# A change to a kernel

A Trainium2 kernel in Tile for eight cores. Each change is traced through the code before it is run; then its result is given, and at the end why.

## The inputs

From the reference program:

~~~python
D_MODEL = 1024
BATCH = 1
SEQ = 1024
DEPTH = 1
DEC_BATCH = 1
DEC_SEQ = 256
PAST_LEN = 128
N_FGROUPS = 4
FGROUP_DIM = 64
F_WIDTH = N_FGROUPS * FGROUP_DIM
N_HEADS = 6
QK_NOPE_DIM = 128
QK_ROPE_DIM = 64
V_HEAD_DIM = 128
QK_HEAD_DIM = QK_NOPE_DIM + QK_ROPE_DIM
Q_LORA_RANK = 384
KV_LORA_RANK = 256
ATTN_WIDTH = N_HEADS * V_HEAD_DIM
MIX_WIDTH = F_WIDTH + ATTN_WIDTH
IN_WIDTH = F_WIDTH + Q_LORA_RANK + KV_LORA_RANK + QK_ROPE_DIM
D_FF = ((8 * D_MODEL // 3 + 255) // 256) * 256
ROPE_THETA = 10000.0
EPS = 1e-6
Q_BLOCK = 128
SM_SCALE = 1.0 / math.sqrt(QK_HEAD_DIM)
kernel_name = "fnet_mla_parallel_encoder"
_drawn_inputs = setup_float32
def setup_float32(seed: int = 0) -> dict:
    key = jax.random.key(0)
    ks = jax.random.split(key, 16)
    f32 = jnp.float32
    def w(k, shape, fan_in):
        return jax.random.normal(k, shape, f32) * (fan_in ** -0.5)
    def gain(k, shape):
        return 1.0 + 0.02 * jax.random.normal(k, shape, f32)
    return {
        "x_prompt": jax.random.normal(ks[0], (BATCH, SEQ, D_MODEL), f32),
        "x_sample": jax.random.normal(ks[1], (DEC_BATCH, DEC_SEQ, D_MODEL), f32),
        "norm_mix_g": gain(ks[2], (DEPTH, D_MODEL)),
        "w_in": w(ks[3], (DEPTH, D_MODEL, IN_WIDTH), D_MODEL),
        "q_norm_g": gain(ks[4], (DEPTH, Q_LORA_RANK)),
        "w_q_up": w(ks[5], (DEPTH, Q_LORA_RANK, N_HEADS * QK_HEAD_DIM), Q_LORA_RANK),
        "kv_norm_g": gain(ks[6], (DEPTH, KV_LORA_RANK)),
        "w_kv_up": w(ks[7], (DEPTH, KV_LORA_RANK, N_HEADS * (QK_NOPE_DIM + V_HEAD_DIM)), KV_LORA_RANK),
        "w_out": w(ks[8], (DEPTH, MIX_WIDTH, D_MODEL), MIX_WIDTH),
        "norm_ffn_g": gain(ks[9], (DEPTH, D_MODEL)),
        "w_gate": w(ks[10], (DEPTH, D_MODEL, D_FF), D_MODEL),
        "w_up": w(ks[11], (DEPTH, D_MODEL, D_FF), D_MODEL),
        "w_down": w(ks[12], (DEPTH, D_FF, D_MODEL), D_FF),
        "final_norm_g": gain(ks[13], (D_MODEL,)),
    }
def setup_float32(seed=0):
    import zlib
    import numpy as np
    out = dict(_drawn_inputs(seed))
    spreads = {}
    factors = {'norm_mix_g': 6.766,
     'q_norm_g': 8.0,
     'kv_norm_g': 8.0,
     'norm_ffn_g': 4.049,
     'final_norm_g': 2.742}
    for name, (base, spread) in spreads.items():
        noise = np.random.default_rng([zlib.crc32(name.encode()), seed]).standard_normal(out[name].shape)
        drawn = base * np.exp(spread * noise) if base else spread * noise
        out[name] = __import__('jax').numpy.asarray(drawn.astype(out[name].dtype))
    for name, factor in factors.items():
        out[name] = (out[name] * factor).astype(out[name].dtype)
    return out
def setup_inputs():
    return {k: jnp.asarray(v).astype(jnp.bfloat16) for k, v in setup_float32(0).items()}
~~~

## The kernel

This version passes the check below.

~~~python
import math
from contextlib import ExitStack
import numpy as np
import concourse.libnrt as L
from concourse import bass, mybir
BF = mybir.dt.bfloat16
FH = mybir.dt.float16
F32 = mybir.dt.float32
AF = mybir.ActivationFunctionType
ALU = mybir.AluOpType
AX = mybir.AxisListType
EPS = 1e-6
SCALE = 1.0 / math.sqrt(192.0)
ALL = [list(range(8))]
def input_shard_spec():
    eight = ("core_a", "core_b", "hbm")
    return {
        "x_prompt": (None, eight, None),
        "x_sample": (None, eight, None),
        "w_gate": (None, None, "hbm"),
        "w_up": (None, None, "hbm"),
        "w_down": (None, "hbm", None),
    }
def _tables():
    inv = 1.0 / (10000.0 ** (np.arange(0, 64, 2, dtype=np.float64) / 64.0))
    rope = np.zeros((8, 128, 2, 160), np.float32)
    for r in range(8):
        pos = np.concatenate([r * 128 + np.arange(128), r * 32 + np.arange(32)])
        ang = inv[np.arange(128) % 32][:, None] * pos[None, :]
        rope[r, :, 0] = np.cos(ang)
        sgn = np.where(np.arange(128) % 64 < 32, -1.0, 1.0)[:, None]
        rope[r, :, 1] = np.sin(ang) * sgn
    dp = np.zeros((8, 128, 8, 2, 128), np.float16)
    ds = np.zeros((8, 128, 2, 2, 32), np.float16)
    n = np.arange(8)[None, :] * 128 + np.arange(128)[:, None]
    p = np.arange(128)
    ns = (p // 16 * 32)[:, None] + np.arange(2)[None, :] * 16 + (p % 16)[:, None]
    for r in range(8):
        s = r * 128 + np.arange(128)
        a = 2 * np.pi * ((n[:, :, None] * s) % 1024) / 1024.0
        dp[r, :, :, 0] = np.cos(a) / 32.0
        dp[r, :, :, 1] = np.sin(a) / 32.0
        s = r * 32 + np.arange(32)
        a = 2 * np.pi * ((ns[:, :, None] * s) % 256) / 256.0
        ds[r, :, :, 0] = np.cos(a) / 16.0
        ds[r, :, :, 1] = np.sin(a) / 16.0
    seq = np.concatenate([dp.reshape(8, 128, 2048), ds.reshape(8, 128, 128)], axis=2)
    m = np.arange(64)
    a = 2 * np.pi * ((m[:, None] * m[None, :]) % 64) / 64.0
    cst = np.zeros((128, 3, 128), np.float16)
    cst[:, 0] = np.eye(128)
    for g in range(2):
        cst[g * 64:g * 64 + 64, 1, g * 64:g * 64 + 64] = np.cos(a) / 8.0
        cst[g * 64:g * 64 + 64, 2, g * 64:g * 64 + 64] = -np.sin(a) / 8.0
    return rope.reshape(8 * 128, 320), seq.reshape(8 * 128, 2176), cst.reshape(128, 384)
def kernel(tc, ins, outs):
    nc = tc.nc
    rope_np, seq_np, cst_np = _tables()
    rope_d = nc.inline_tensor(rope_np, name="rope_tab")
    seq_d = nc.inline_tensor(seq_np, name="seq_tab")
    cst_d = nc.inline_tensor(cst_np, name="cst_tab")
    mm = nc.tensor.matmul
    NB = 11
    NA = 6
    def kp(ap):
        return ap.rearrange("(k p) c -> p k c", p=128)
    with ExitStack() as es:
        P = es.enter_context(tc.sbuf_pool(name="cst", bufs=1))
        WK = es.enter_context(tc.sbuf_pool(name="wk", bufs=2))
        PB = es.enter_context(tc.psum_pool(name="psb", bufs=2))
        PS = es.enter_context(tc.psum_pool(name="ps", bufs=4))
        kv_guard = tc.sbuf_pool(name="kv", bufs=1, side="right", reuse_waits="tile")
        KV = kv_guard.__enter__()
        e_guard = tc.sbuf_pool(name="early", bufs=1, side="left", reuse_waits="tile")
        E = e_guard.__enter__()
        def bank(shape):
            t = PS.tile([128, 512], F32, tag="ps", name="ps")
            n = int(np.prod(shape))
            if len(shape) == 1:
                return t[:, 0:n]
            if len(shape) == 2:
                return t[:, 0:n].rearrange("p (a b) -> p a b", b=shape[1])
            return t[:, 0:n].rearrange("p (a b c) -> p a b c", b=shape[1], c=shape[2])
        def big():
            return PB.tile([128, 1024], F32, tag="big", name="big")
        def after(inst, gate, sync=True):
            tc.add_manual_dep(inst.ins, gate.ins.name, mybir.DependencyInfo(
                mybir.DependencyClass.Sync if sync else mybir.DependencyClass.NoSync, mybir.DependencyReason.DATA),
                reason="order of the DMA queue")
        KA = KV.tile([128, 8, 4, 128], FH, name="KA")
        KB = KV.tile([128, 8, 3, 128], FH, name="KB")
        KS = KV.tile([128, 8, 7, 32], FH, name="KS")
        VA = KV.tile([128, 8, 384], FH, name="VA")
        VB = KV.tile([128, 8, 640], FH, name="VB")
        VS = KV.tile([128, 2, 1024], FH, name="VS")
        hall = P.tile([128, 2, 8, 160], FH, name="hall")
        drP = P.tile([128, 1024], BF, name="drP")
        drS = P.tile([128, 256], BF, name="drS")
        goP = P.tile([128, 8, 1024], BF, name="goP")
        goS = P.tile([128, 8, 256], BF, name="goS")
        cc = es.enter_context(tc.collective(
            replica_groups=ALL,
            shared_outs=[KA[:], KB[:], KS[:], VA[:], VB[:], VS[:], hall[:, 1, :, :], drP[:], drS[:], goP[:], goS[:]],
            sems=12))
        sKA, sKB, sKS, sVA, sVB, sVS, sHP, sHS, sDP, sDS, sGP, sGS = cc.sems
        nc.scalar.preload_act_table_set("natural_log_exp_and_others")
        pid = nc.sync.partition_id()
        xP = P.tile([128, 1024], BF, name="xP")
        xS = P.tile([128, 1024], BF, name="xS")
        w_in = E.tile([128, 8, 960], BF, name="w_in")
        w_q = E.tile([128, 3, 1152], BF, name="w_q")
        w_kv = E.tile([128, 2, 1536], BF, name="w_kv")
        w_out = P.tile([128, 8, 1024], BF, name="w_out")
        rope = E.tile([128, 2, 160], F32, name="rope")
        seq = E.tile([128, 2176], FH, name="seq")
        cst = P.tile([128, 3, 128], FH, name="cst")
        grow = E.tile([21, 128], BF, name="grow")
        gfin = P.tile([128, 1024], BF, name="gfin")
        wguA = P.tile([128, 2, 8, NA * 128], BF, name="wguA")
        nc.vector.memset(xS[:], 0.0)
        wi = kp(ins["w_in"][0, :, :])
        nc.sync.dma_start(out=xP[:], in_=ins["x_prompt"][0, :, :])
        nc.sync.dma_start(out=xS[0:32, :], in_=ins["x_sample"][0, :, :])
        nc.scalar.dma_start(out=cst[:], in_=cst_d[:, :].rearrange("p (a b) -> p a b", a=3))
        nc.scalar.dma_start(out=grow[0:8, :], in_=ins["norm_mix_g"][0, :].rearrange("(k p) -> k p", p=128))
        nc.sync.dma_start(out=w_in[:, :, 640:960], in_=wi[:, :, 640:960])
        nc.scalar.dma_start(out=grow[8:11, :], in_=ins["q_norm_g"][0, :].rearrange("(k p) -> k p", p=128))
        nc.scalar.dma_start(out=grow[11:13, :], in_=ins["kv_norm_g"][0, :].rearrange("(k p) -> k p", p=128))
        nc.scalar.dma_start(out=grow[13:21, :], in_=ins["norm_ffn_g"][0, :].rearrange("(k p) -> k p", p=128))
        nc.sync.dma_start(out=rope[:], in_=rope_d[bass.ds(pid * 128, 128), :].rearrange("p (a b) -> p a b", a=2))
        nc.sync.dma_start(out=w_kv[:], in_=kp(ins["w_kv_up"][0, :, :]))
        nc.sync.dma_start(out=w_in[:, :, 256:640], in_=wi[:, :, 256:640])
        nc.sync.dma_start(out=w_q[:], in_=kp(ins["w_q_up"][0, :, :]))
        ones = P.tile([128, 3, 128], BF, name="ones")
        nc.vector.memset(ones[:, 0, :], 1.0 / 256.0)
        nc.vector.memset(ones[:, 1, :], 1.0 / 128.0)
        nc.vector.memset(ones[:, 2, :], 1.0 / 1024.0)
        epst = P.tile([128, 4], F32, name="epst")
        nc.vector.memset(epst[:, 0:1], EPS)
        nc.vector.memset(epst[:, 1:2], 3.0 * EPS)
        nc.vector.memset(epst[:, 2:3], -0.5)
        nc.vector.memset(epst[:, 3:4], math.log(SCALE))
        ss = P.tile([128, 2], F32, name="ss")
        nc.vector.memset(ss[:], 1.0)
        ident = cst[:, 0, :]
        identb = P.tile([128, 128], BF, name="identb")
        nc.vector.tensor_copy(identb[:], ident)
        pair = P.tile([128, 128], F32, name="pair")
        def rstd(out, in_, e=0, log_scale=False):
            m = in_.shape[0]
            nc.scalar.activation(out, in_, AF.Ln, bias=epst[0:m, e:e + 1])
            if log_scale:
                nc.scalar.activation(out, out, AF.Exp, scale=-0.5, bias=epst[0:m, 3:4])
            else:
                nc.scalar.activation(out, out, AF.Exp, scale=-0.5)
        xnP = E.tile([128, 1024], FH, name="xnP")
        xnS = E.tile([128, 1024], FH, name="xnS")
        junk = P.tile([128, 1024], BF, name="junk")
        junkS = E.tile([32, 1024], BF, name="junkS")
        rsx = P.tile([128, 2], F32, name="rsx")
        nc.scalar.activation(junk[:], xP[:], AF.Square, scale=1.0 / 32.0, accum_out=ss[:, 0:1])
        nc.vector.scalar_tensor_tensor(junkS[:], xS[0:32, :], 1.0 / 1024.0, xS[0:32, :], op0=ALU.mult, op1=ALU.mult,
                                       accum_out=ss[0:32, 1:2])
        rstd(rsx[:], ss[:])
        nc.vector.tensor_scalar(xnP[:], xP[:], rsx[:, 0:1], None, op0=ALU.mult)
        nc.vector.tensor_scalar(xnS[:], xS[:], rsx[:, 1:2], None, op0=ALU.mult)
        gT = P.tile([128, 21], F32, name="gT")
        gps = bank([21])
        mm(gps, lhsT=grow[:, :], rhs=identb[0:21, 0:21], start=True, stop=True)
        nc.vector.tensor_copy(gT[:], gps)
        nc.vector.tensor_scalar(gT[:, 8:11], gT[:, 8:11], math.sqrt(3.0), None, op0=ALU.mult)
        xnT = E.tile([128, 8, 160], FH, name="xnT")
        for k0 in range(0, 8, 2):
            ps = bank([2, 160])
            for j in range(2):
                k = k0 + j
                mm(ps[:, j, 0:128], lhsT=xnP[:, k * 128:k * 128 + 128], rhs=ident, start=True, stop=True)
                mm(ps[:, j, 128:160], lhsT=xnS[:, k * 128:k * 128 + 128], rhs=ident[:, 0:32], start=True, stop=True)
            if k0 % 4 == 0:
                nc.vector.tensor_tensor(xnT[:, k0:k0 + 2, :], ps, gT[:, k0:k0 + 2].unsqueeze(2).broadcast_to([128, 2, 160]),
                                        op=ALU.mult)
            else:
                for j in range(2):
                    k = k0 + j
                    nc.scalar.activation(xnT[:, k, :], ps[:, j, :], AF.Copy, scale=gT[:, k:k + 1])
        KAo = E.tile([128, 4, 128], FH, name="KAo")
        KBo = E.tile([128, 3, 128], FH, name="KBo")
        KSo = E.tile([128, 7, 32], FH, name="KSo")
        VAo = E.tile([128, 384], FH, name="VAo")
        VBo = E.tile([128, 640], FH, name="VBo")
        VSo = E.tile([32, 1024], FH, name="VSo")
        ckvg = E.tile([128, 2, 160], FH, name="ckvg")
        sqkv = E.tile([128, 2, 160], BF, name="sqkv")
        for b in range(2):
            ps = bank([160])
            for k in range(8):
                mm(ps, lhsT=w_in[:, k, 640 + b * 128:768 + b * 128], rhs=xnT[:, k, :], start=k == 0, stop=k == 7)
            nc.scalar.activation(sqkv[:, b, :], ps, AF.Square)
            nc.vector.tensor_scalar(ckvg[:, b, :], ps, gT[:, 11 + b:12 + b], None, op0=ALU.mult)
        ps = bank([160])
        for b in range(2):
            mm(ps, lhsT=ones[:, 0, :], rhs=sqkv[:, b, :], start=b == 0, stop=b == 1)
        rkv = E.tile([128, 160], F32, name="rkv")
        rstd(rkv[:], ps)
        def rope_mm(ps, w, k0, k1, cols, rhs):
            for k in range(k0, k1):
                for e in range(2):
                    mm(ps[e * 64:e * 64 + 64, 0, :], lhsT=w[:, k, cols[e]:cols[e] + 64], rhs=rhs[:, k, :],
                       start=k == k0, stop=k == k1 - 1, tile_position=(0, e * 64))
            for k in range(k0, k1):
                for e in range(4):
                    c = cols[e // 2] + 32 * (1 - e % 2)
                    mm(ps[e * 32:e * 32 + 32, 1, :], lhsT=w[:, k, c:c + 32], rhs=rhs[:, k, :],
                       start=k == k0, stop=k == k1 - 1, tile_position=(0, e * 32))
        ps = bank([2, 160])
        rope_mm(ps, w_in, 0, 8, (896, 896), xnT)
        rt = WK.tile([128, 2, 160], F32, name="rt", tag="rt")
        nc.vector.tensor_tensor(rt[:], ps, rope[:], op=ALU.mult)
        nc.vector.tensor_tensor(KAo[:, 3, :], rt[:, 0, 0:128], rt[:, 1, 0:128], op=ALU.add)
        nc.vector.tensor_tensor(KSo[:, 6, :], rt[:, 0, 128:160], rt[:, 1, 128:160], op=ALU.add)
        def khead(g, dst):
            ps = bank([3, 160])
            for j in range(3):
                c = (g * 3 + j) * 256
                for b in range(2):
                    mm(ps[:, j, :], lhsT=w_kv[:, b, c:c + 128], rhs=ckvg[:, b, :], start=b == 0, stop=b == 1)
            nc.vector.tensor_tensor(dst[:, 0:3, :], ps[:, :, 0:128], rkv[:, 0:128].unsqueeze(1).broadcast_to([128, 3, 128]),
                                    op=ALU.mult)
            nc.vector.tensor_tensor(KSo[:, 3 * g:3 * g + 3, :], ps[:, :, 128:160],
                                    rkv[:, 128:160].unsqueeze(1).broadcast_to([128, 3, 32]), op=ALU.mult)
        def bcast(dst, src, sem, pat="R p f -> S p R f", **kw):
            cc.remote_dma_broadcast_einops(dst, src, remote_sem=sem, repeat=pat, **kw)
            return cc.last_trigger
        khead(0, KAo)
        bcast(KA[:].rearrange("p r a b -> p r (a b)"), KAo[:].rearrange("p a b -> p (a b)"), sKA)
        psr = bank([2])
        for b in range(2):
            mm(psr[:, 0:1], lhsT=sqkv[:, b, 0:128], rhs=ones[:, 0, 0:1], start=b == 0, stop=b == 1)
        for b in range(2):
            mm(psr[0:32, 1:2], lhsT=sqkv[:, b, 128:160], rhs=ones[:, 0, 0:1], start=b == 0, stop=b == 1)
        rkt = E.tile([128, 2], F32, name="rkt")
        rstd(rkt[:, 0:1], psr[:, 0:1])
        rstd(rkt[0:32, 1:2], psr[0:32, 1:2])
        wv = w_kv[:].rearrange("p k (h t c) -> p k h t c", h=6, t=2)
        def vhead(g, M, t0, dst, col):
            ps = bank([3, 128])
            for b in range(2):
                mm(ps[0:M], lhsT=ckvg[:, b, t0:t0 + M], rhs=wv[:, b, 3 * g:3 * g + 3, 1, :], start=b == 0, stop=b == 1)
            nc.scalar.activation(dst.rearrange("p (a b) -> p a b", a=3), ps[0:M], AF.Copy, scale=rkt[0:M, col:col + 1])
        vhead(0, 128, 0, VAo[:], 0)
        tva = bcast(VA[:], VAo[:], sVA)
        gate = P.tile([1, 4], F32, name="gate")
        g1 = nc.gpsimd.memset(gate[:, 0:1], 0.0)
        after(g1, tva, sync=False)
        dw = nc.sync.dma_start(out=w_in[:, :, 0:256], in_=wi[:, :, 0:256])
        after(dw, g1)
        khead(1, KBo)
        bcast(KB[:].rearrange("p r a b -> p r (a b)"), KBo[:].rearrange("p a b -> p (a b)"), sKB)
        bcast(KS[:].rearrange("p r a b -> p r (a b)"), KSo[:].rearrange("p a b -> p (a b)"), sKS)
        vhead(1, 128, 0, VBo[:, 0:384], 0)
        for g in range(2):
            vhead(g, 32, 128, VSo[:, 384 * g:384 * g + 384], 1)
        cqg = E.tile([128, 3, 160], FH, name="cqg")
        sqq = E.tile([128, 3, 160], BF, name="sqq")
        for b in range(3):
            ps = bank([160])
            for k in range(8):
                mm(ps, lhsT=w_in[:, k, 256 + b * 128:384 + b * 128], rhs=xnT[:, k, :], start=k == 0, stop=k == 7)
            nc.scalar.activation(sqq[:, b, :], ps, AF.Square)
            nc.vector.tensor_scalar(cqg[:, b, :], ps, gT[:, 8 + b:9 + b], None, op0=ALU.mult)
        ps = bank([160])
        for b in range(3):
            mm(ps, lhsT=ones[:, 1, :], rhs=sqq[:, b, :], start=b == 0, stop=b == 2)
        rq = E.tile([128, 160], F32, name="rq")
        rstd(rq[:], ps, 1, log_scale=True)
        csq = E.tile([128, 2, 160], F32, name="csq")
        nc.vector.tensor_tensor(csq[:], rope[:], rq[:].unsqueeze(1).broadcast_to([128, 2, 160]), op=ALU.mult)
        qT = P.tile([128, 6, 160], FH, name="qT")
        qrz = P.tile([128, 6, 160], FH, name="qrz")
        nc.gpsimd.memset(qrz[:], 0.0)
        for g in range(2):
            ps = bank([3, 160])
            for j in range(3):
                h = 3 * g + j
                for b in range(3):
                    mm(ps[:, j, :], lhsT=w_q[:, b, h * 192:h * 192 + 128], rhs=cqg[:, b, :], start=b == 0, stop=b == 2)
            nc.vector.tensor_tensor(qT[:, 3 * g:3 * g + 3, :], ps, rq[:].unsqueeze(1).broadcast_to([128, 3, 160]), op=ALU.mult)
        for j in range(3):
            ps = bank([2, 160])
            rope_mm(ps, w_q, 0, 3, (j * 384 + 128, j * 384 + 320), cqg)
            rt = WK.tile([128, 2, 160], F32, name="rt", tag="rt")
            nc.vector.tensor_tensor(rt[:], ps, csq[:], op=ALU.mult)
            for e in range(2):
                q = slice(e * 64, e * 64 + 64)
                nc.vector.tensor_tensor(qrz[q, 2 * j + e, :], rt[q, 0, :], rt[q, 1, :], op=ALU.add)
        cc.wait_inc(sKA, 16, acquire=[KA[:]])
        cc.wait_inc(sVA, 16, acquire=[VA[:]])
        for (M, t0, dst) in ((128, 0, VBo[:, 384:640]), (32, 128, VSo[:, 768:1024])):
            ps = bank([256])
            for k in range(8):
                mm(ps[0:M], lhsT=xnT[:, k, t0:t0 + M], rhs=w_in[:, k, 0:256], start=k == 0, stop=k == 7)
            nc.scalar.activation(dst, ps[0:M], AF.Copy)
        bcast(VB[:], VBo[:], sVB)
        tvs = bcast(VS[:], VSo[:], sVS, "R (t p) f -> S (R p) t f", sizes={"t": 2})
        g2 = nc.gpsimd.memset(gate[:, 1:2], 0.0)
        after(g2, tvs, sync=False)
        cc.wait_inc(sKB, 16, acquire=[KB[:]])
        cc.wait_inc(sKS, 16, acquire=[KS[:]])
        cc.wait_inc(sVB, 16, acquire=[VB[:]])
        cc.wait_inc(sVS, 16, acquire=[VS[:]])
        nc.vector.memset(goP[:], 0.0)
        nc.vector.memset(goS[:], 0.0)
        nc.vector.memset(pair[:], 0.0)
        for a in range(4):
            for b in range(4):
                nc.vector.tensor_copy(pair[a * 32:a * 32 + 32, b * 32:b * 32 + 32], cst[a * 32:a * 32 + 32, 0, a * 32:a * 32 + 32])
        def load(out, in_):
            d = nc.sync.dma_start(out=out, in_=in_)
            after(d, g2)
        load(seq[:], seq_d[bass.ds(pid * 128, 128), :])
        for c in range(2):
            load(w_out[:, :, c * 512:c * 512 + 512], kp(ins["w_out"][0, :, :])[:, :, c * 512:c * 512 + 512])
        wg = kp(ins["w_gate"][0, :, :])
        wu = kp(ins["w_up"][0, :, :])
        wd = kp(ins["w_down"][0, :, :])
        for b in range(0, NA, 2):
            for v, w in enumerate((wg, wu)):
                load(wguA[:, v, :, b * 128:b * 128 + 256], w[:, :, b * 128:b * 128 + 256])
        mixT = P.tile([128, 8, 160], FH, name="mixT")
        def prompt_head(h):
            K = KA if h < 3 else KB
            S = big()
            for c in range(2):
                sl = S[:, c * 512:c * 512 + 512]
                mm(sl, lhsT=qT[:, h, 0:128], rhs=K[:, 4 * c:4 * c + 4, h % 3, :], start=True, stop=False)
                mm(sl, lhsT=qrz[:, h, 0:128], rhs=KA[:, 4 * c:4 * c + 4, 3, :], start=False, stop=True)
            mx = WK.tile([128, 4], F32, name="mx", tag="mx")
            nc.vector.reduce_max(mx[:, 0:1], S[:], axis=AX.X, negate=True)
            Pt = WK.tile([128, 1024], FH, name="Pt", tag="Pt")
            nc.scalar.activation(Pt[:], S[:], AF.Exp, bias=mx[:, 0:1], accum_out=mx[:, 2:3])
            nc.vector.reciprocal(mx[:, 3:4], mx[:, 2:3])
            dg = WK.tile([128, 128], FH, name="dg", tag="dg")
            nc.vector.tensor_scalar(dg[:], ident, mx[:, 3:4], None, op0=ALU.mult)
            PT = WK.tile([128, 8, 128], FH, name="PT", tag="PT")
            for c in range(2):
                ps = bank([4, 128])
                for j in range(4):
                    r = 4 * c + j
                    mm(ps[:, j, :], lhsT=Pt[:, r * 128:r * 128 + 128], rhs=dg[:], start=True, stop=True)
                if c == 0:
                    nc.scalar.activation(PT[:, 0:4, :], ps, AF.Copy)
                else:
                    nc.vector.tensor_copy(PT[:, 4:8, :], ps)
            ps = bank([128])
            for r in range(8):
                v = VA[:, r, h * 128:h * 128 + 128] if h < 3 else VB[:, r, h * 128 - 384:h * 128 - 256]
                mm(ps, lhsT=v, rhs=PT[:, r, :], start=r == 0, stop=r == 7)
            nc.scalar.activation(mixT[:, 2 + h, 0:128], ps, AF.Copy)
        def sample_heads(g, nh):
            M = nh * 32
            ps = bank([256])
            for e in range(nh):
                h = g * 4 + e
                sl = ps[e * 32:e * 32 + 32, :]
                mm(sl, lhsT=qT[:, h, 128:160], rhs=KS[:, :, h, :], start=True, stop=False, tile_position=(0, e * 32))
                mm(sl, lhsT=qrz[:, h, 128:160], rhs=KS[:, :, 6, :], start=False, stop=True, tile_position=(0, e * 32))
            mx = WK.tile([128, 4], F32, name="mx", tag="mx")
            Pt = WK.tile([128, 2, 8, 16], FH, name="Pts", tag="Pts")
            if M < 128:
                nc.vector.memset(mx[:], 1.0)
                nc.vector.memset(Pt[:], 0.0)
            nc.vector.reduce_max(mx[0:M, 0:1], ps[0:M], axis=AX.X, negate=True)
            nc.scalar.activation(Pt[0:M].rearrange("p t r i -> p r t i"), ps[0:M].rearrange("p (r t i) -> p r t i", r=8, t=2),
                                 AF.Exp, bias=mx[0:M, 0:1], accum_out=mx[0:M, 2:3])
            nc.vector.reciprocal(mx[:, 3:4], mx[:, 2:3])
            dg = WK.tile([128, 128], FH, name="dg", tag="dg")
            nc.vector.tensor_scalar(dg[:], ident, mx[:, 3:4], None, op0=ALU.mult)
            PT = WK.tile([128, 2, 128], FH, name="PTs", tag="PTs")
            ps2 = bank([2, 128])
            for t in range(2):
                mm(ps2[:, t, :], lhsT=Pt[:, t, :, :].rearrange("p r i -> p (r i)"), rhs=dg[:], start=True, stop=True)
            nc.vector.tensor_copy(PT[:], ps2)
            ps3 = bank([4, 32])
            for e in range(nh):
                h = g * 4 + e
                for t in range(2):
                    mm(ps3[:, e, :], lhsT=VS[:, t, h * 128:h * 128 + 128], rhs=PT[:, t, e * 32:e * 32 + 32],
                       start=t == 0, stop=t == 1)
            nc.vector.tensor_copy(mixT[:, 2 + 4 * g:2 + 4 * g + nh, 128:160], ps3[:, 0:nh, :])
        ab = E.tile([128, 2, 2, 160], FH, name="ab")
        def fourier(f):
            ps = bank([2, 128])
            for r in range(8):
                mm(ps.rearrange("p a b -> p (a b)"), lhsT=VB[:, r, 384 + f * 128:512 + f * 128],
                   rhs=seq[:, r * 256:r * 256 + 256], start=r == 0, stop=r == 7)
            nc.scalar.activation(ab[:, f, :, 0:128], ps, AF.Copy)
            ps = bank([2, 32])
            for t in range(2):
                mm(ps.rearrange("p a b -> p (a b)"), lhsT=VS[:, t, 768 + f * 128:896 + f * 128],
                   rhs=seq[:, 2048 + t * 64:2112 + t * 64], start=t == 0, stop=t == 1)
            nc.vector.tensor_copy(ab[:, f, :, 128:160], ps)
            ps = bank([160])
            mm(ps, lhsT=cst[:, 1, :], rhs=ab[:, f, 0, :], start=True, stop=False)
            mm(ps, lhsT=cst[:, 2, :], rhs=ab[:, f, 1, :], start=False, stop=True)
            nc.vector.tensor_copy(mixT[:, f, :], ps)
        for h in range(5):
            prompt_head(h)
        sample_heads(0, 4)
        prompt_head(5)
        sample_heads(1, 2)
        for f in range(2):
            fourier(f)
        e_guard.__exit__(None, None, None)
        lt_guard = tc.sbuf_pool(name="late", bufs=1, side="left", reuse_waits="tile")
        LT = lt_guard.__enter__()
        wguB = LT.tile([128, 2, 8, (NB - NA) * 128], BF, name="wguB")
        for b in range(NA, NB, 2):
            hi = min(NB, b + 2)
            for v, w in enumerate((wg, wu)):
                load(wguB[:, v, :, (b - NA) * 128:(hi - NA) * 128], w[:, :, b * 128:hi * 128])
        dsP = LT.tile([128, 1024], BF, name="dsP")
        dsS = LT.tile([128, 256], BF, name="dsS")
        oP = LT.tile([128, 1024], BF, name="oP")
        oS = LT.tile([128, 256], BF, name="oS")
        x2b = LT.tile([128, 8, 160], BF, name="x2b")
        x2g = LT.tile([128, 8, 160], F32, name="x2g")
        sq2 = LT.tile([128, 8, 160], BF, name="sq2")
        actP = LT.tile([128, NB, 2, 128], BF, name="actP")
        actS = LT.tile([128, NB, 2, 32], BF, name="actS")
        kv_guard.__exit__(None, None, None)
        wd_guard = tc.sbuf_pool(name="wd", bufs=1, side="right", reuse_waits="tile")
        WD = wd_guard.__enter__()
        wdn = WD.tile([128, NB, 1024], BF, name="wdn")
        for b in range(0, NB, 4):
            hi = min(NB, b + 4)
            load(wdn[:, b:hi, :], wd[:, b:hi, :])
        gfS = P.tile([128, 256], BF, name="gfS")
        for q in range(4):
            load(gfS[q * 32:q * 32 + 32, :], ins["final_norm_g"][q * 256:q * 256 + 256].unsqueeze(0).broadcast_to([32, 256]))
        load(gfin[:], ins["final_norm_g"][:].unsqueeze(0).broadcast_to([128, 1024]))
        sp = big()
        for d in range(8):
            ps = bank([160])
            for i, k in enumerate((2, 3, 4, 5, 6, 7, 0, 1)):
                mm(ps, lhsT=w_out[:, k, d * 128:d * 128 + 128], rhs=mixT[:, k, :], start=i == 0, stop=i == 7)
                if i == 0:
                    mm(ps[:, 0:128], lhsT=xP[:, d * 128:d * 128 + 128], rhs=identb[:], start=False, stop=False)
                    mm(ps[:, 128:160], lhsT=xS[:, d * 128:d * 128 + 128], rhs=identb[:, 0:32], start=False, stop=False)
            nc.scalar.activation(sq2[:, d, :], ps, AF.Square)
            nc.scalar.activation(x2g[:, d, :], ps, AF.Copy, scale=gT[:, 13 + d:14 + d])
            nc.vector.tensor_copy(x2b[:, d, :], ps)
            mm(sp[:, 0:160], lhsT=ones[:, 2, :], rhs=sq2[:, d, :], start=d == 0, stop=d == 7)
        r2 = LT.tile([128, 160], F32, name="r2")
        rstd(r2[:], sp[:, 0:160])
        nc.scalar.preload_act_table(AF.Silu)
        for k0 in range(0, 8, 4):
            nc.vector.tensor_tensor(hall[:, 0, k0:k0 + 4, 0:128], x2g[:, k0:k0 + 4, 0:128],
                                    r2[:, 0:128].unsqueeze(1).broadcast_to([128, 4, 128]), op=ALU.mult)
        nc.vector.tensor_tensor(hall[:, 0, :, 128:160], x2g[:, :, 128:160],
                                r2[:, 128:160].unsqueeze(1).broadcast_to([128, 8, 32]), op=ALU.mult)
        def p2p_pair(dst, src, sem):
            for arm in tc.SwitchCoreId(engines=[mybir.EngineType.Pool], n=128):
                cc.remote_dma(dst, src, remote_sem=sem, pid=arm.pa.pnc ^ 1, routing_id=arm.pa.rid, dma_engine_mask=0xFFFF)
                cc.wait_inc(sem, 16, acquire=[dst])
        def p2p_gather(dst, src, sem):
            for arm in tc.SwitchCoreId(engines=[mybir.EngineType.Pool], n=128):
                r = arm.logical % 8
                base = arm.logical - r
                phys = [L.logical_to_physical_core_id(base + k) for k in range(8)]
                cc.remote_dma(dst[:, r, :], src, remote_sem=sem, pid=phys[0] % 8, routing_id=arm.pa.rid,
                              dma_engine_mask=L.get_dma_mask_from_physical(int(arm), phys[0]))
                if r == 0:
                    exp = sum(bin(L.get_dma_mask_from_physical(q, phys[0])).count("1") for q in phys)
                    cc.wait_inc(sem, exp, acquire=[dst])
        p2p_pair(hall[:, 1, :, :], hall[:, 0, :, :], sHP)
        def wslice(v, k, b):
            if b < NA:
                return wguA[:, v, k, b * 128:b * 128 + 128]
            return wguB[:, v, k, (b - NA) * 128:(b - NA) * 128 + 128]
        def act_out(b, act, ps, t0, n):
            sg = WK.tile([128, 2, n], F32, name="sg", tag="sg%d" % n)
            nc.scalar.activation(sg[:], ps[:, 0, :, :], AF.Silu)
            nc.vector.tensor_tensor(act[:, b, :, :], sg[:], ps[:, 1, :, :], op=ALU.mult)
        def gu_mm(ps, b, s0, s1, t0, n):
            for v in range(2):
                for k in range(8):
                    mm(ps[:, v, s0:s1, :], lhsT=wslice(v, k, b), rhs=hall[:, s0:s1, k, t0:t0 + n], start=k == 0, stop=k == 7)
        first = [bank([2, 2, 128]) for _ in range(3)]
        for b in range(3):
            gu_mm(first[b], b, 0, 1, 0, 128)
        for b in range(3):
            gu_mm(first[b], b, 1, 2, 0, 128)
            act_out(b, actP, first[b], 0, 128)
        for b in range(3, NB):
            ps = bank([2, 2, 128])
            gu_mm(ps, b, 0, 2, 0, 128)
            act_out(b, actP, ps, 0, 128)
        def downP(s, acc, last):
            for c in range(2):
                for b in range(NB):
                    mm(acc[:, c * 512:c * 512 + 512], lhsT=actP[:, b, s, :], rhs=wdn[:, b, c * 512:c * 512 + 512],
                       start=b == 0, stop=last and b == NB - 1)
        accR = big()
        downP(1, accR, True)
        nc.scalar.activation(dsP[:, 0:512], accR[:, 0:512], AF.Copy)
        nc.vector.tensor_copy(dsP[:, 512:1024], accR[:, 512:1024])
        p2p_pair(drP[:], dsP[:], sDP)
        acc = big()
        downP(0, acc, False)
        for k in range(8):
            mm(acc[:, k * 128:k * 128 + 128], lhsT=x2b[:, k, 0:128], rhs=identb[:], start=False, stop=k % 4 == 3)
        x3 = LT.tile([128, 1024], F32, name="x3")
        sf = LT.tile([128, 6], F32, name="sf")
        for c in range(2):
            sl = slice(c * 512, c * 512 + 512)
            nc.vector.tensor_tensor(x3[:, sl], acc[:, sl], drP[:, sl], op=ALU.add)
            nc.scalar.activation(junk[:, sl], x3[:, sl], AF.Square, scale=1.0 / 32.0, accum_out=sf[:, c:c + 1])
        nc.vector.scalar_tensor_tensor(sf[:, 2:3], sf[:, 0:1], EPS, sf[:, 1:2], op0=ALU.add, op1=ALU.add)
        nc.gpsimd.tensor_tensor(sf[:, 3:4], sf[:, 2:3], epst[:, 2:3], op=ALU.pow)
        nc.vector.scalar_tensor_tensor(oP[:], x3[:], sf[:, 3:4], gfin[:], op0=ALU.mult, op1=ALU.mult)
        p2p_gather(goP[:], oP[:], sGP)
        for r0 in range(0, 8, 2):
            nc.sync.dma_start(out=outs[0][0, r0 * 128:r0 * 128 + 256, :].rearrange("(r p) f -> p r f", r=2), in_=goP[:, r0:r0 + 2, :])
        for b in range(NB):
            ps = bank([2, 2, 32])
            gu_mm(ps, b, 0, 2, 128, 32)
            act_out(b, actS, ps, 128, 32)
        def downS(s, acc):
            for b in range(NB):
                for q in range(4):
                    mm(acc[q * 32:q * 32 + 32, :], lhsT=actS[:, b, s, :], rhs=wdn[:, b, q * 256:q * 256 + 256],
                       start=b == 0, stop=b == NB - 1, tile_position=(0, q * 32))
        ps = bank([256])
        downS(1, ps)
        nc.vector.tensor_copy(dsS[:], ps)
        p2p_pair(drS[:], dsS[:], sDS)
        ps = bank([256])
        downS(0, ps)
        psx = bank([256])
        for k in range(8):
            q = k // 2
            c = (k % 2) * 128
            mm(psx[q * 32:q * 32 + 32, c:c + 128], lhsT=x2b[:, k, 128:160], rhs=identb[:], start=True, stop=True,
               tile_position=(0, q * 32))
        x3s = LT.tile([128, 256], F32, name="x3s")
        x2t = LT.tile([128, 256], F32, name="x2t")
        nc.vector.tensor_copy(x2t[:], psx)
        nc.vector.tensor_tensor(x2t[:], ps, x2t[:], op=ALU.add)
        nc.vector.tensor_tensor(x3s[:], x2t[:], drS[:], op=ALU.add)
        nc.scalar.activation(junk[:, 0:256], x3s[:], AF.Square, scale=1.0 / 32.0, accum_out=sf[:, 4:5])
        pst = bank([1])
        mm(pst, lhsT=pair[:], rhs=sf[:, 4:5], start=True, stop=True)
        sg2 = LT.tile([128, 2], F32, name="sg2")
        nc.vector.tensor_scalar(sg2[:, 0:1], pst, EPS, None, op0=ALU.add)
        nc.gpsimd.tensor_tensor(sg2[:, 1:2], sg2[:, 0:1], epst[:, 2:3], op=ALU.pow)
        nc.vector.scalar_tensor_tensor(oS[:], x3s[:], sg2[:, 1:2], gfS[:], op0=ALU.mult, op1=ALU.mult)
        p2p_gather(goS[:], oS[:], sGS)
        for q in range(4):
            nc.sync.dma_start(out=outs[1][0, :, q * 256:q * 256 + 256].rearrange("(r t) f -> t r f", r=8),
                              in_=goS[q * 32:q * 32 + 32, :, :])
        wd_guard.__exit__(None, None, None)
        lt_guard.__exit__(None, None, None)
~~~

## The check

Each version is built for the chip and then run in the instruction-level simulator with its race detector on. The run must end, and the outputs must be finite and agree with the reference within bounds. A version can fail by a data race, a semaphore race, a deadlock, NaN or inf, wrong values, a read of memory that it has not written, or a refusal by the build. The simulator fills memory that was never written with NaN and refuses most reads of bytes that still belong to an earlier tile. Tile gives a tile its slot at its first write; tiles of one tag take their slots in the order in which the code first writes them, while other ready work may be reordered; a deadlock over slots is found when the kernel is built.

## Change 1, to the kernel above

~~~diff
--- before.py
+++ after.py
@@ -59,6 +59,7 @@
     rope_d = nc.inline_tensor(rope_np, name="rope_tab")
     seq_d = nc.inline_tensor(seq_np, name="seq_tab")
     cst_d = nc.inline_tensor(cst_np, name="cst_tab")
+    pair_d = nc.inline_tensor(np.tile(np.eye(32, dtype=np.float32), (4, 4)), name="pair_tab")
     mm = nc.tensor.matmul
     NB = 11
     NA = 6
@@ -150,9 +151,8 @@
             m = in_.shape[0]
             nc.scalar.activation(out, in_, AF.Ln, bias=epst[0:m, e:e + 1])
             if log_scale:
-                nc.scalar.activation(out, out, AF.Exp, scale=-0.5, bias=epst[0:m, 3:4])
-            else:
-                nc.scalar.activation(out, out, AF.Exp, scale=-0.5)
+                return nc.scalar.activation(out, out, AF.Exp, scale=-0.5, bias=epst[0:m, 3:4])
+            return nc.scalar.activation(out, out, AF.Exp, scale=-0.5)
         xnP = E.tile([128, 1024], FH, name="xnP")
         xnS = E.tile([128, 1024], FH, name="xnS")
         junk = P.tile([128, 1024], BF, name="junk")
@@ -232,7 +232,7 @@
             cc.remote_dma_broadcast_einops(dst, src, remote_sem=sem, repeat=pat, **kw)
             return cc.last_trigger
         khead(0, KAo)
-        bcast(KA[:].rearrange("p r a b -> p r (a b)"), KAo[:].rearrange("p a b -> p (a b)"), sKA)
+        tka = bcast(KA[:].rearrange("p r a b -> p r (a b)"), KAo[:].rearrange("p a b -> p (a b)"), sKA)
         psr = bank([2])
         for b in range(2):
             mm(psr[:, 0:1], lhsT=sqkv[:, b, 0:128], rhs=ones[:, 0, 0:1], start=b == 0, stop=b == 1)
@@ -248,15 +248,18 @@
                 mm(ps[0:M], lhsT=ckvg[:, b, t0:t0 + M], rhs=wv[:, b, 3 * g:3 * g + 3, 1, :], start=b == 0, stop=b == 1)
             nc.scalar.activation(dst.rearrange("p (a b) -> p a b", a=3), ps[0:M], AF.Copy, scale=rkt[0:M, col:col + 1])
         vhead(0, 128, 0, VAo[:], 0)
-        tva = bcast(VA[:], VAo[:], sVA)
+        bcast(VA[:], VAo[:], sVA)
         gate = P.tile([1, 4], F32, name="gate")
         g1 = nc.gpsimd.memset(gate[:, 0:1], 0.0)
-        after(g1, tva, sync=False)
+        after(g1, tka, sync=False)
         dw = nc.sync.dma_start(out=w_in[:, :, 0:256], in_=wi[:, :, 0:256])
         after(dw, g1)
         khead(1, KBo)
         bcast(KB[:].rearrange("p r a b -> p r (a b)"), KBo[:].rearrange("p a b -> p (a b)"), sKB)
-        bcast(KS[:].rearrange("p r a b -> p r (a b)"), KSo[:].rearrange("p a b -> p (a b)"), sKS)
+        tks = bcast(KS[:].rearrange("p r a b -> p r (a b)"), KSo[:].rearrange("p a b -> p (a b)"), sKS)
+        zeros = [nc.gpsimd.memset(t[:].rearrange("p r f -> p (r f)").bitcast(F32), 0.0) for t in (goP, goS)]
+        for z in zeros:
+            after(z, tks, sync=False)
         vhead(1, 128, 0, VBo[:, 0:384], 0)
         for g in range(2):
             vhead(g, 32, 128, VSo[:, 384 * g:384 * g + 384], 1)
@@ -300,7 +303,9 @@
             for k in range(8):
                 mm(ps[0:M], lhsT=xnT[:, k, t0:t0 + M], rhs=w_in[:, k, 0:256], start=k == 0, stop=k == 7)
             nc.scalar.activation(dst, ps[0:M], AF.Copy)
-        bcast(VB[:], VBo[:], sVB)
+        tvb = bcast(VB[:], VBo[:], sVB)
+        for z in zeros:
+            after(tvb, z)
         tvs = bcast(VS[:], VSo[:], sVS, "R (t p) f -> S (R p) t f", sizes={"t": 2})
         g2 = nc.gpsimd.memset(gate[:, 1:2], 0.0)
         after(g2, tvs, sync=False)
@@ -308,15 +313,10 @@
         cc.wait_inc(sKS, 16, acquire=[KS[:]])
         cc.wait_inc(sVB, 16, acquire=[VB[:]])
         cc.wait_inc(sVS, 16, acquire=[VS[:]])
-        nc.vector.memset(goP[:], 0.0)
-        nc.vector.memset(goS[:], 0.0)
-        nc.vector.memset(pair[:], 0.0)
-        for a in range(4):
-            for b in range(4):
-                nc.vector.tensor_copy(pair[a * 32:a * 32 + 32, b * 32:b * 32 + 32], cst[a * 32:a * 32 + 32, 0, a * 32:a * 32 + 32])
         def load(out, in_):
             d = nc.sync.dma_start(out=out, in_=in_)
             after(d, g2)
+        load(pair[:], pair_d[:, :])
         load(seq[:], seq_d[bass.ds(pid * 128, 128), :])
         for c in range(2):
             load(w_out[:, :, c * 512:c * 512 + 512], kp(ins["w_out"][0, :, :])[:, :, c * 512:c * 512 + 512])
@@ -451,8 +451,8 @@
             nc.vector.tensor_copy(x2b[:, d, :], ps)
             mm(sp[:, 0:160], lhsT=ones[:, 2, :], rhs=sq2[:, d, :], start=d == 0, stop=d == 7)
         r2 = LT.tile([128, 160], F32, name="r2")
-        rstd(r2[:], sp[:, 0:160])
-        nc.scalar.preload_act_table(AF.Silu)
+        rlast = rstd(r2[:], sp[:, 0:160])
+        after(nc.scalar.preload_act_table(AF.Silu), rlast, sync=False)
         for k0 in range(0, 8, 4):
             nc.vector.tensor_tensor(hall[:, 0, k0:k0 + 4, 0:128], x2g[:, k0:k0 + 4, 0:128],
                                     r2[:, 0:128].unsqueeze(1).broadcast_to([128, 4, 128]), op=ALU.mult)
~~~

### Trace

1. Hunks in order.
   - `pair_d`: a DRAM inline table, `np.tile(np.eye(32),(4,4))`, f32 [128,128].
   - `rstd` now returns its last `activation`.
   - `tka` names the last trigger of the KA broadcast.
   - `g1` hangs on `tka` instead of `tva`, which moves the gate of the DMA `dw` into `w_in[:, :, 0:256]`.
   - `zeros`: two Pool memsets of `goP` and `goS` through an F32 bitcast, NoSync after `tks`.
   - `tvb`, the VB trigger, gets a Sync edge from both memsets.
   - The VectorE memsets of `goP`, `goS` and `pair` and the 16 copies into `pair` go; `load(pair[:], pair_d[:, :])` comes.
   - The Silu table preload is placed NoSync after `rlast`.
   - No PSUM bank, pool tag or semaphore count is touched, and no SBUF tile is added.

2. `pair` values. The old loop copied `cst[a*32:.., 0, a*32:..]`, a diagonal 32 block of `np.eye(128)`, into every block (a, b). So `pair[a*32+i, b*32+j]` was 1 for i = j and 0 otherwise. `np.tile(np.eye(32),(4,4))` gives row 33: ones at columns 1, 33, 65, 97; the old block (1, b) with i = 1 gives the same four columns. First row: columns 0, 32, 64, 96; last row 127: 31, 63, 95, 127. The dtype is f32 on both sides, so the load from the sync queue does not cast. The values match.

3. Who writes `pair` before its read? The only read is `mm(pst, lhsT=pair[:], rhs=sf[:, 4:5], ...)`, near the end. The writer is now one DMA over all 128 partitions and 512 bytes each, traced earlier in the text, so Tile records a read-after-write dependency and makes the matmul wait on DMA completion. `load` is defined just above the call, and `g2` above that. All bytes are covered.

4. Could the load wait on something that waits on it? `after(d, g2)` needs `g2`, a Pool memset of `gate[:, 1:2]`, which follows `tvs`. The VB and VS sources need TensorE, ScalarE and `dw`; none needs `pair`. No cycle arises there.

5. `g1` and `dw`. `g1` is a Pool memset with a NoSync edge to `tka`, traced before it. `dw` has a Sync edge to `g1`. It writes columns 0:256 of `w_in`; the first reader is `rhs=w_in[:, k, 0:256]` in the xf products before `bcast(VB...)`. That dependency comes from the tile access, not from the gate. Earlier readers use columns 256:640 and 640:960, disjoint. The earlier gate can only let the DMA begin sooner, competing with VA traffic. `tva` has no remaining user: `after(g1, tva, ...)` was its only one and it is gone.

6. The memset operands. `goP` is BF16 [128, 8, 1024]; flattened it is [128, 8192], contiguous, and as F32 [128, 4096]. `goS` is [128, 8, 256], flattened 2048, as F32 1024. Both have even counts, and tiles are padded to whole multiples of 32 bytes per partition, so the 4-byte alignment holds. GpSimd may write SBUF, and `memset` is among its operations. A zero F32 word is two zero BF16 values, so every byte of both buffers is written on every core. In particular cores other than rank 0 still have finite zeros when the output DMAs read `goP[:, r0:r0 + 2, :]`.

7. Is the zeroing ordered against remote writes? Core 0's `goP` receives `dst[:, r, :]` from all eight cores in `p2p_gather`. If core 0's memset ran after a peer's write, it would erase data, and a detector would see two unordered writes. The chain now is: memset completes; `after(tvb, z)` with the default `sync=True` for each of the two; the VB trigger on core 0 fires; VB data with its `sVB` increments reaches each peer; the peer does `cc.wait_inc(sVB, 16, acquire=[VB[:]])`; later the peer issues its gather. The gather's source `oP` depends on `mixT`, which uses VB through `fourier` and heads 3 to 5, so it cannot run ahead of that wait. An edge from `tvb` also suffices if the broadcast consists of several triggers, since 16 needs the last one too.

8. Does NoSync suffice anywhere in that chain? The edge `z` after `tks` only places the memsets in the Pool order; they share no bytes with KS or `KSo`. The edge that carries correctness, into `tvb`, is Sync. This matters because the Trainium skill's GPSIMD page warns that the eight Q7 cores are not held together by consecutive Pool instructions; a real wait on completion is present here.

9. Local order of `goP`. On core 0, memset, own gather, `cc.wait_inc(sem, exp, acquire=[dst])`, then the output DMA follow in the traced order, and all touch `goP`. The removed VectorE memsets had no `after` edge to or from other instructions. The chain of step 7 replaces their position after the VS wait with an explicit one.

10. Deadlock through Pool. Pool order by text: KA, VA, `g1`, KB, KS triggers, two memsets, waits on `sKA` and `sVA`, VB and VS triggers, `g2`, the remaining waits. The memsets read nothing and depend on `tks`. If the scheduler moved them past the KA and VA waits, those are met by triggers every core issues before VB. Every core runs the same order, so no core withholds a trigger another needs for it.

11. Semaphore counts: each of the twelve is still raised and waited on by the same calls; 16 for each broadcast, `exp` for the gather. No increment moved.

12. Silu preload. `rlast` is the Exp in `rstd(r2[:], ...)`; the `log_scale` False path reaches the new `return`. Both instructions are on ScalarE, which is strict FIFO, so NoSync order is enough to keep the table switch behind the Exp. Callers that ignore the return value are unaffected, and the two branches compute as before. The body of `preload_act_table` is not printed; `after` needs an object with `.ins` from it, and nothing printed contradicts that. Later ScalarE work is Silu, Copy and Square; final rsqrt steps use `ALU.pow` on Pool.

13. Weighing. No operand, count or value departs from what is needed. The riskiest new access is the early Pool memset of `goP` against peers' gather writes; `for z in zeros: after(tvb, z)` closes it. A small doubt remains over the unprinted return value of the preload and the bitcast. The forecast is that the check will be passed.

Verdict before the run: it passes the check (chance of passing: 85 in 100).

### Result

The version passed the check.

## Why change 1 passed

A near version failed with a data race:

~~~text
concourse.bass_interp.WorkerRaceCondition: Worker process crashed during simulation: 1 (exit code 1)
Worker 1 raised bass_rust.RaceCondition: Multi-core race on goP_121: prior op issued by core 0, current op issued by core 3 (detected on core 0)
WRITE(goP_121) without proper synchronization with prior op WRITE(goP_121) which is core 0 Pool instruction #7, but this WRITE is only synchronized with core 0 Pool instructions through #6.
Prior Instruction I-339 :  PL Memset out=[dt.float32@goP_121_set:[[4096, 128], [1, 4096]]] mode=Const constant=0  layer=timed_kernel
[cut]
~~~

From that version to this one:

~~~diff
--- before.py
+++ after.py
@@ -258,6 +258,7 @@
         bcast(KB[:].rearrange("p r a b -> p r (a b)"), KBo[:].rearrange("p a b -> p (a b)"), sKB)
         tks = bcast(KS[:].rearrange("p r a b -> p r (a b)"), KSo[:].rearrange("p a b -> p (a b)"), sKS)
-        for t in (goP, goS):
-            after(nc.gpsimd.memset(t[:].rearrange("p r f -> p (r f)").bitcast(F32), 0.0), tks, sync=False)
+        zeros = [nc.gpsimd.memset(t[:].rearrange("p r f -> p (r f)").bitcast(F32), 0.0) for t in (goP, goS)]
+        for z in zeros:
+            after(z, tks, sync=False)
         vhead(1, 128, 0, VBo[:, 0:384], 0)
         for g in range(2):
@@ -303,5 +304,7 @@
                 mm(ps[0:M], lhsT=xnT[:, k, t0:t0 + M], rhs=w_in[:, k, 0:256], start=k == 0, stop=k == 7)
             nc.scalar.activation(dst, ps[0:M], AF.Copy)
-        bcast(VB[:], VBo[:], sVB)
+        tvb = bcast(VB[:], VBo[:], sVB)
+        for z in zeros:
+            after(tvb, z)
         tvs = bcast(VS[:], VSo[:], sVS, "R (t p) f -> S (R p) t f", sizes={"t": 2})
         g2 = nc.gpsimd.memset(gate[:, 1:2], 0.0)
~~~

The place most exposed is core 0's early Pool memset of `goP` against the gather writes that its peers send into the same bytes. The line that keeps it right is `after(tvb, z)`, whose default `sync=True` makes core 0's VB trigger wait for each memset's completion. A peer's gather sends `oP`, which comes from `mixT`, hence from `VB`. Reads of `VB` wait for 16 on `sVB`: 2 from each of 8 senders, so core 0's share is needed. Every gather write therefore follows core 0's zeroing.

The near version had the same memsets with only a NoSync edge to `tks`, and `bcast(VB[:], VBo[:], sVB)` without the edge. Its message names the pair: core 0's Pool memset, instruction #7, and core 3's write, synchronized only "through #6". Pool order put the memset before later triggers, but none was shown to wait for its completion. The rule comes from the message and from the Trainium skill's GPSIMD page: completion gates whatever waits on the instruction's semaphore, and does not hold back the next Pool instruction.

The blamed memset, that of `goP`, is not in the earlier passing kernel, which zeroed `goP` on VectorE; its printed lines do not show which edge ordered that. No chip run is shown.

The trace in hindsight. Step 7 decided it, with step 8 on the Sync edge. Step 11, "each of the twelve is still raised and waited on", is false: `sHS` is only unpacked, so eleven are used. Step 10, "waits on `sKA` and `sVA`" in the Pool order, is false: `cc.wait_inc` by default executes nothing there and delays later accesses of the acquired buffers. Its list also leaves out the Pool memset of `qrz`, traced after the two memsets and before the VB trigger; that changes nothing in the outcome. Step 7's "that wait" is in truth carried by the peer's reads of `VB`, so its conclusion stands. Step 9, "their position after the VS wait", is false for the same reason: that wait held no VectorE memset. Step 12 rested on the unprinted `preload_act_table`; the pass settles for the check that its result suits `after`, and step 6's bitcast builds.

To carry over. When zeroing of a buffer that peers write remotely is moved to Pool, check that a completion-synchronized order runs from the zeroing to every peer's write, as here through a Sync edge into a send whose data that write depends on; a NoSync edge to an earlier trigger does not give that.
